# A change to a kernel

A Trainium2 kernel in Tile for eight cores. Each change is traced through the code before it is run; then its result is given, and at the end why.

## The inputs

From the reference program:

~~~python
D_MODEL = 1024
BATCH = 1
SEQ = 512
DEPTH = 2
CHUNK = 64
LEFT_CHUNKS = 8
BAND = (LEFT_CHUNKS + 1) * CHUNK
N_AB_LAYERS = (DEPTH + 1) // 2
N_C_LAYERS = DEPTH // 2
A_HEADS = 8
A_HEAD_DIM = 64
A_WIDTH = A_HEADS * A_HEAD_DIM
REL_CLIP = 128
B_HEADS = 8
B_HEAD_SIZE = 64
B_WIDTH = B_HEADS * B_HEAD_SIZE
W_LORA = 64
A_LORA = 64
G_LORA = 128
V_LORA = 32
DECAY_SCALE = 0.606531
GN_EPS = 64e-5
B_COLS = 3 * B_WIDTH + W_LORA + A_LORA + G_LORA
B_SPLITS = (B_WIDTH, 2 * B_WIDTH, 3 * B_WIDTH, 3 * B_WIDTH + W_LORA, 3 * B_WIDTH + W_LORA + A_LORA)
AB_IN_COLS = 3 * A_WIDTH + B_COLS
AB_MIX_WIDTH = A_WIDTH + B_WIDTH
D_RNN = 1280
C_BLOCKS = 10
C_BLOCK_W = D_RNN // C_BLOCKS
CONV_W = 4
RG_C = 8.0
D_FF = 2816
NORM_EPS = 1e-6
NEG_INF = -1e30
kernel_name = 'hybrid_chunked_attn_rwkv7_rglru_macaron'
_first_inputs = setup_float32
_narrow_inputs = setup_float32
~~~

The reference program's inputs, by name, type and shape, before any split over the cores:

~~~text
x: bfloat16 [1, 512, 1024]
norm_ffn: bfloat16 [2, 2, 1024]
ffn_w_gate: bfloat16 [2, 2, 1024, 2816]
ffn_w_up: bfloat16 [2, 2, 1024, 2816]
ffn_w_down: bfloat16 [2, 2, 2816, 1024]
norm_mix: bfloat16 [2, 1024]
ab_w_in: bfloat16 [1, 1024, 3328]
ab_w_out: bfloat16 [1, 1024, 1024]
att_rel_bias: bfloat16 [1, 8, 257]
rwkv_mu: bfloat16 [1, 1792]
rwkv_w0: bfloat16 [1, 512]
rwkv_w_up: bfloat16 [1, 64, 512]
rwkv_a0: bfloat16 [1, 512]
rwkv_a_up: bfloat16 [1, 64, 512]
rwkv_g_up: bfloat16 [1, 128, 512]
rwkv_k_k: bfloat16 [1, 512]
rwkv_k_a: bfloat16 [1, 512]
rwkv_r_k: bfloat16 [1, 8, 64]
rwkv_ln_w: bfloat16 [1, 512]
rwkv_ln_b: bfloat16 [1, 512]
rwkv_v0: bfloat16 [0, 512]
rwkv_v_down: bfloat16 [0, 512, 32]
rwkv_v_up: bfloat16 [0, 32, 512]
c_w_in: bfloat16 [1, 1024, 2560]
c_conv_w: bfloat16 [1, 4, 1280]
c_conv_b: bfloat16 [1, 1280]
c_wa: bfloat16 [1, 10, 128, 128]
c_ba: bfloat16 [1, 1280]
c_wx: bfloat16 [1, 10, 128, 128]
c_bx: bfloat16 [1, 1280]
c_lambda: bfloat16 [1, 1280]
c_w_out: bfloat16 [1, 1280, 1024]
norm_final: bfloat16 [1024]
~~~

## The kernel

This version passes the check below.

~~~python
import math
import concourse.bass as bass
from concourse import mybir
BF = mybir.dt.bfloat16
F32 = mybir.dt.float32
I32 = mybir.dt.int32
ALU = mybir.AluOpType
ACTF = mybir.ActivationFunctionType
AX = mybir.AxisListType
GROUPS = [list(range(8))]
CORES = ("core_a", "core_b", "hbm")
HT = 256
DECAY = 0.606531
MAGIC = 1597463007.0
NEG = -1e30
EPS_HI = 9.98377799987793e-07
GELU_C = 0.7978845608028654
def input_shard_spec():
    return {
        "ffn_w_gate": (None, None, None, CORES),
        "ffn_w_up": (None, None, None, CORES),
        "ffn_w_down": (None, None, CORES, None),
        "att_rel_bias": (None, CORES, None),
        "rwkv_w0": (None, CORES),
        "rwkv_w_up": (None, None, CORES),
        "rwkv_a0": (None, CORES),
        "rwkv_a_up": (None, None, CORES),
        "rwkv_g_up": (None, None, CORES),
        "rwkv_k_k": (None, CORES),
        "rwkv_k_a": (None, CORES),
        "rwkv_r_k": (None, CORES, None),
        "rwkv_ln_w": (None, CORES),
        "rwkv_ln_b": (None, CORES),
    }
def kernel(tc, ins, outs):
    nc = tc.nc
    V, S, P, PE, SP = nc.vector, nc.scalar, nc.gpsimd, nc.tensor, nc.sync
    out = outs[0]
    x = ins["x"]
    dbg = globals().get("DBG")
    from contextlib import ExitStack
    with ExitStack() as es:
        const = es.enter_context(tc.sbuf_pool(name="const", bufs=1))
        wts = es.enter_context(tc.sbuf_pool(name="wts", bufs=1))
        act = es.enter_context(tc.sbuf_pool(name="act", bufs=1))
        ps = es.enter_context(tc.psum_pool(name="ps", bufs=2))
        dram = es.enter_context(tc.tile_pool(name="dram", bufs=1, space=bass.MemoryType.DRAM))
        nps = [0]
        def bank(tag, shape, dt=F32):
            nps[0] += 1
            return ps.tile(shape, dt, tag=tag, name=f"ps{nps[0]}")
        pid = SP.partition_id()
        pidv = V.partition_id()
        wg, wu, wd = {}, {}, {}
        def load_ffn(f):
            l, i = divmod(f, 2)
            g = wts.tile([128, 8, 352], BF, tag="wg", name=f"wg{f}", bufs=3)
            u = wts.tile([128, 8, 352], BF, tag="wu", name=f"wu{f}", bufs=3)
            d = wts.tile([128, 3, 1024], BF, tag="wd", name=f"wd{f}", bufs=3)
            SP.dma_start(out=g[:], in_=ins["ffn_w_gate"][l, i].rearrange("(k p) c -> p k c", p=128))
            SP.dma_start(out=u[:], in_=ins["ffn_w_up"][l, i].rearrange("(k p) c -> p k c", p=128))
            SP.dma_start(out=d[:, 0:2, :], in_=ins["ffn_w_down"][l, i, 0:256].rearrange("(k p) c -> p k c", p=128))
            SP.dma_start(out=d[0:96, 2, :], in_=ins["ffn_w_down"][l, i, 256:352])
            wg[f], wu[f], wd[f] = g, u, d
        own = const.tile([64, 1024], BF, name="own")
        SP.dma_start(out=own[0:32, :], in_=x[0, bass.ds(pid * 32, 32), :])
        SP.dma_start(out=own[32:64, :], in_=x[0, bass.ds(pid * 32 + HT, 32), :])
        nrow = const.tile([56, 128], BF, name="nrow")
        S.dma_start(out=nrow[0:32, :], in_=ins["norm_ffn"].rearrange("a b (k p) -> (a b k) p", p=128))
        S.dma_start(out=nrow[32:48, :], in_=ins["norm_mix"].rearrange("a (k p) -> (a k) p", p=128))
        S.dma_start(out=nrow[48:56, :], in_=ins["norm_final"].rearrange("(k p) -> k p", p=128))
        load_ffn(0)
        prA = const.tile([16, 128], BF, name="prA")
        P.memset(prA[:], 0.0)
        prC = const.tile([16, 128], BF, name="prC")
        P.memset(prC[:], 0.0)
        h64 = pid * 64
        mu = ins["rwkv_mu"]
        def prow(r, c, n, src, rows=1):
            t, r = (prA, r) if r < 11 else (prC, r - 11)
            SP.dma_start(out=t[r:r + rows, c:c + n], in_=src)
        prow(0, 64, 64, mu[0:1, bass.ds(h64 + 1024, 64)])
        prow(1, 0, 64, mu[0:1, bass.ds(h64 + 512, 64)])
        prow(1, 64, 64, mu[0:1, bass.ds(h64, 64)])
        prow(2, 0, 128, mu[0, 1536:1792].rearrange("(a b) -> a b", a=2), 2)
        prow(4, 0, 64, ins["rwkv_w0"][:])
        prow(5, 0, 64, ins["rwkv_a0"][:])
        prow(6, 0, 64, ins["rwkv_k_k"][:])
        prow(7, 0, 64, ins["rwkv_k_a"][:])
        prow(8, 0, 64, ins["rwkv_r_k"][0])
        prow(9, 64, 64, ins["rwkv_ln_w"][:])
        prow(10, 64, 64, ins["rwkv_ln_b"][:])
        hrel = dram.tile([640], BF, name="hrel")
        rel = ins["att_rel_bias"]
        SP.dma_start(out=hrel[0:256], in_=rel[0, 0, 1:257])
        SP.dma_start(out=hrel[256:640].unsqueeze(1), in_=rel[0, 0, 256:257].unsqueeze(0).to_broadcast([384, 1]))
        mixw = wts.tile([128, 8192], BF, tag="mixw", name="mixw")
        wab = mixw[:, 0:5120].rearrange("p (k c) -> p k c", k=8)
        abin = ins["ab_w_in"]
        for n, base in ((0, 2048), (1, 1536), (4, 1024), (5, 2560), (8, 0), (9, 512)):
            SP.dma_start(
                out=wab[:, :, n * 64:(n + 1) * 64],
                in_=abin[0, :, bass.ds(h64 + base, 64)].rearrange("(k p) c -> p k c", p=128),
            )
        SP.dma_start(out=wab[:, :, 128:256], in_=abin[0, :, 3072:3200].rearrange("(k p) c -> p k c", p=128))
        SP.dma_start(out=wab[:, :, 384:512], in_=abin[0, :, 3200:3328].rearrange("(k p) c -> p k c", p=128))
        wz = wts.tile([128, 2, 64], BF, name="wz")
        P.memset(wz[:], 0.0)
        SP.dma_start(out=wz[0:64, 0, :], in_=ins["rwkv_w_up"][0])
        SP.dma_start(out=wz[64:128, 1, :], in_=ins["rwkv_a_up"][0])
        gup = wts.tile([128, 64], BF, name="gup")
        SP.dma_start(out=gup[:], in_=ins["rwkv_g_up"][0])
        wrev = const.tile([128, 512], BF, name="wrev")
        hap = hrel[0:128]
        SP.dma_start(out=wrev[:], in_=bass.AP(tensor=hap.tensor, offset=hap.offset, ap=[[1, 128], [1, 512]]))
        wo = mixw[:, 5120:6144]
        SP.dma_start(out=wo[0:64, :], in_=ins["ab_w_out"][0, bass.ds(h64, 64), :])
        SP.dma_start(out=wo[64:128, :], in_=ins["ab_w_out"][0, bass.ds(h64 + 512, 64), :])
        load_ffn(1)
        load_ffn(2)
        q4 = SP.snap(pid // 4)
        b2 = SP.snap(pid * 32 + 1024)
        b2f = SP.snap(q4 * 128 + 1024)
        b1 = SP.snap(pid * 128)
        prow(11, 0, 128, ins["c_conv_w"][0, :, bass.ds(b1, 128)], 4)
        prow(15, 0, 128, ins["c_conv_w"][0, :, bass.ds(b2f, 128)], 4)
        prow(19, 0, 128, ins["c_conv_b"][0:1, bass.ds(b1, 128)])
        prow(20, 0, 128, ins["c_conv_b"][0:1, bass.ds(b2f, 128)])
        prow(21, 0, 128, ins["c_ba"][0:1, bass.ds(b1, 128)])
        prow(22, 0, 128, ins["c_bx"][0:1, bass.ds(b1, 128)])
        prow(23, 0, 128, ins["c_lambda"][0:1, bass.ds(b1, 128)])
        prow(24, 0, 32, ins["c_ba"][0:1, bass.ds(b2, 32)])
        prow(24, 32, 32, ins["c_bx"][0:1, bass.ds(b2, 32)])
        prow(25, 0, 32, ins["c_lambda"][0:1, bass.ds(b2, 32)])
        wc = wts.tile([128, 8, 416], BF, name="wc")
        cin = ins["c_w_in"]
        def wcol(c, n, off):
            SP.dma_start(out=wc[:, :, c:c + n], in_=cin[0, :, bass.ds(off, n)].rearrange("(k p) c -> p k c", p=128))
        wcol(0, 128, pid * 128 + 1280)
        wcol(128, 128, q4 * 128 + 2304)
        wcol(256, 128, b1)
        wcol(384, 32, b2)
        wax = wts.tile([128, 2, 128], BF, name="wax")
        SP.dma_start(out=wax[:, 0, :], in_=ins["c_wa"][0, bass.ds(pid, 1)].rearrange("a c d -> (a c) d"))
        SP.dma_start(out=wax[:, 1, :], in_=ins["c_wx"][0, bass.ds(pid, 1)].rearrange("a c d -> (a c) d"))
        wax2f = wts.tile([128, 2, 128], BF, name="wax2f")
        SP.dma_start(out=wax2f[:, 0, :], in_=ins["c_wa"][0, bass.ds(q4 + 8, 1)].rearrange("a c d -> (a c) d"))
        SP.dma_start(out=wax2f[:, 1, :], in_=ins["c_wx"][0, bass.ds(q4 + 8, 1)].rearrange("a c d -> (a c) d"))
        wco = wts.tile([128, 2, 1024], BF, name="wco")
        SP.dma_start(out=wco[:, 0, :], in_=ins["c_w_out"][0, bass.ds(b1, 128), :])
        SP.dma_start(out=wco[0:32, 1, :], in_=ins["c_w_out"][0, bass.ds(b2, 32), :])
        load_ffn(3)
        ident = const.tile([128, 128], BF, name="ident")
        P.memset(ident[:], 1.0)
        P.affine_select(out=ident[:], in_=ident[:], compare_op=ALU.is_equal, fill=0.0, base=0,
                        pattern=[[-1, 128]], channel_multiplier=1)
        onesn = const.tile([128, 128], BF, name="onesn")
        V.memset(onesn[:], 1.0 / 1024)
        epsr = const.tile([1, 64], BF, name="epsr")
        V.memset(epsr[:, 0:32], EPS_HI)
        V.memset(epsr[:, 32:64], 1e-6 - EPS_HI)
        ones1 = const.tile([128, 128], BF, name="ones1")
        V.memset(ones1[:], 1.0)
        onesm = const.tile([128, 64], BF, name="onesm")
        V.memset(onesm[:], 1.0 / 64)
        gT = const.tile([128, 7, 8], F32, name="gT")
        pA = const.tile([128, 16], F32, name="pA")
        pC = const.tile([128, 16], F32, name="pC")
        omu = const.tile([128, 4], F32, name="omu")
        hb = const.tile([128, 8], F32, name="hb")
        biasc = const.tile([128, 4], F32, name="biasc")
        V.memset(biasc[:, 0:1], math.log(0.5))
        msk = const.tile([128, 5, 128], BF, name="msk")
        cmask = const.tile([128, 2, 64], BF, name="cmask")
        rst = const.tile([64, 4, 64], BF, name="rst")
        wb = const.tile([128, 512], BF, name="wb")
        lam = const.tile([128, 4, 2], F32, name="lam")
        cc = const.tile([128, 2, 2], F32, name="cc")
        sel = const.tile([128, 32], BF, name="sel")
        wax2 = wts.tile([128, 2, 32], BF, name="wax2")
        xr = [const.tile([128, 256], F32, name=f"xr{h}") for h in range(2)]
        def pc(r, lo=0, hi=128):
            return pA[lo:hi, r:r + 1] if r < 11 else pC[lo:hi, r - 11:r - 10]
        def setup_ab():
            for n, (val, strict, cm) in enumerate(((-1.0, True, 1), (-1.0, True, -1), (1.0, False, -1), (1.0, True, -1), (1.0, False, -1))):
                P.memset(msk[:, n, :], val)
                P.affine_select(out=msk[:, n, :], in_=msk[:, n, :], compare_op=ALU.is_gt if strict else ALU.is_ge,
                                fill=0.0, base=0, pattern=[[-cm, 128]], channel_multiplier=cm)
                if cm == 1:
                    P.memset(msk[64:128, n, 0:64], 0.0)
                else:
                    P.memset(msk[0:64, n, 64:128], 0.0)
            P.memset(cmask[:], 0.0)
            P.memset(cmask[0:64, 0, :], 1.0)
            P.memset(cmask[64:128, 1, :], 1.0)
            P.memset(rst[:], 1.0)
            P.memset(rst[:, :, 0:1], 0.0)
            P.memset(wrev[0:64, 0:64], NEG)
            V.tensor_copy(wb[:], wrev[:, ::-1])
            pp = bank("dn", [128, 16], BF)
            PE.transpose(pp[:], prA[:], ident[0:16, 0:16])
            V.tensor_copy(pA[:], pp[:])
            V.tensor_scalar(omu[:], pA[:, 0:4], -1.0, 1.0, ALU.mult, ALU.add)
            V.tensor_scalar_mul(hb[:, 0:2], pA[:, 4:6], 0.5)
            V.tensor_scalar_mul(hb[:, 5:6], pA[:, 7:8], 0.5)
            V.tensor_scalar(hb[:, 6:7], pA[:, 7:8], -0.5, 1.0, ALU.mult, ALU.add)
        def setup_c():
            pp = bank("dn", [128, 16], BF)
            PE.transpose(pp[:], prC[:], ident[0:16, 0:16])
            V.tensor_copy(pC[:], pp[:])
            V.tensor_scalar_mul(hb[:, 2:4], pC[:, 10:12], 0.5)
            V.tensor_scalar_mul(hb[:, 4:5], pC[:, 13:14], 0.5)
            for n, r in enumerate((12, 14)):
                V.tensor_copy(lam[:, 0, n:n + 1], pC[:, r:r + 1])
            S.activation(lam[:, 1, :], lam[:, 0, :], ACTF.Abs)
            S.activation(lam[:, 1, :], lam[:, 1, :], ACTF.Exp, scale=-1.0)
            S.activation(lam[:, 1, :], lam[:, 1, :], ACTF.Ln, bias=1.0)
            V.tensor_scalar(lam[:, 2, :], lam[:, 0, :], -1.0, 0.0, ALU.mult, ALU.max)
            V.tensor_add(lam[:, 1, :], lam[:, 1, :], lam[:, 2, :])
            V.tensor_scalar_mul(cc[:, 0, :], lam[:, 1, :], -8.0)
            V.tensor_scalar_mul(cc[:, 1, :], lam[:, 1, :], -4.0)
            q4v = V.snap((pidv % 4) * 32)
            V.tensor_copy(sel[:], ident[:, bass.ds(q4v, 32)])
            V.tensor_copy(wax2[:], wax2f[:, :, bass.ds(q4v, 32)])
        def rsqrt(y, m, t, q):
            V.tensor_scalar(y.bitcast(I32), m.bitcast(I32), -0.5, MAGIC, ALU.mult, ALU.add)
            V.tensor_mul(t, m, y)
            V.tensor_mul(t, t, y)
            V.tensor_scalar(q, t, 0.375, -1.25, ALU.mult, ALU.add)
            V.tensor_mul(q, q, t)
            V.scalar_tensor_tensor(y, q, 1.875, y, ALU.add, ALU.mult)
        def exchange(dst, src, stream, **pat):
            with tc.collective(replica_groups=GROUPS, shared_outs=[dst], sems=1, stream=stream) as c:
                (recv,) = c.sems
                inc = c.remote_dma_broadcast_einops(dst, src, remote_sem=recv, **pat)
                c.wait_inc(recv, inc, acquire=[dst], expected_ns=2200)
        def gather(h, src):
            dst = act.tile([128, 8, 256], BF, name=f"xn_{h}", bufs=2)
            exchange(dst[:], src[:], f"ag{h}", repeat="R p f -> S p R f")
            return dst
        def reduce_piece(h, p, snd, f):
            rv = act.tile([128, 8, 128], BF, name=f"rv_{h}{p}")
            exchange(rv[:], snd[:].rearrange("p s k t -> p s (k t)"), f"rs{h}{p}", rearrange="R p S f -> S p R f")
            t1 = act.tile([128, 4, 128], BF, name=f"ra_{h}")
            V.tensor_add(t1[:], rv[:, 0:4, :], rv[:, 4:8, :])
            t2 = act.tile([128, 2, 128], BF, name=f"rb_{h}")
            V.tensor_add(t2[:], t1[:, 0:2, :], t1[:, 2:4, :])
            t3 = act.tile([128, 128], F32, name=f"rc_{h}")
            V.tensor_add(t3[:], t2[:, 0, :], t2[:, 1, :])
            xs = xr[h][:, p * 128:(p + 1) * 128]
            V.scalar_tensor_tensor(xs, t3[:], f, xs, ALU.mult, ALU.add)
        def square(h, sq, xg, p, gi):
            c = slice(p * 128, (p + 1) * 128)
            S.activation(sq[:, c], xr[h][:, c], ACTF.Square)
            V.tensor_mul(xg[:, 4 * p:4 * p + 4, :], xr[h][:, c].rearrange("p (k t) -> p k t", k=4),
                         gT[:, gi, 4 * p:4 * p + 4].unsqueeze(2).to_broadcast([128, 4, 32]))
        def normed(h, sq, xg):
            mp = bank("dn", [128, 32])
            PE.matmul(mp[:], ones1[0:1, :], epsr[:, 0:32], start=True, stop=False)
            PE.matmul(mp[:], ones1[0:1, :], epsr[:, 32:64], start=False, stop=False)
            for k in range(8):
                PE.matmul(mp[:], onesn[:], sq[:, k * 32:(k + 1) * 32], start=False, stop=(k == 7))
            y = act.tile([128, 32], F32, name=f"rstd_{h}")
            ta = act.tile([128, 32], F32, name=f"rta_{h}")
            tb = act.tile([128, 32], F32, name=f"rtb_{h}")
            rsqrt(y[:], mp[:], ta[:], tb[:])
            xn = act.tile([128, 256], BF, name=f"xns_{h}")
            V.tensor_mul(xn[:].rearrange("p (k t) -> p k t", k=8), xg[:],
                         y[:].unsqueeze(1).to_broadcast([128, 8, 32]))
            return xn
        def normalise(h, gi):
            sq = act.tile([128, 256], BF, name=f"sq_{h}")
            xg = act.tile([128, 8, 32], F32, name=f"xg_{h}")
            return sq, xg
        def project_out(h, parts, f, gi, cost):
            sq, xg = normalise(h, gi)
            for p in range(2):
                snd = act.tile([128, 8, 4, 32], BF, name=f"snd_{h}{p}")
                for k2 in range(2):
                    o = bank("dn", [128, 2, 256])
                    for q in range(2):
                        ko = 4 * p + 2 * k2 + q
                        for n, (w, r) in enumerate(parts):
                            PE.matmul(o[:, q, :], w(ko), r, start=(n == 0), stop=(n == len(parts) - 1))
                    S.copy(snd[:, :, 2 * k2:2 * k2 + 2, :].rearrange("p s k t -> p k s t"),
                           o[:].rearrange("p k (s t) -> p k s t", s=8))
                reduce_piece(h, p, snd, f)
                square(h, sq, xg, p, gi)
                yield cost / 2, (0.0 if p == 0 else 4.6)
            xn = normed(h, sq, xg)
            yield 0.4, 0.0
            return xn
        def rhs_of(xnv, k):
            return xnv[:].rearrange("p r (k t) -> p r k t", k=8)[:, :, k, :]
        MT = (128, 128, 96)
        def ffn(f, h, xnv, gi):
            hT = act.tile([128, 3, 256], BF, name=f"hT_{h}")
            for m in range(3):
                w = MT[m]
                gu = bank("gu", [128, 2, 256])
                for i, wm in enumerate((wg[f], wu[f])):
                    for k in range(8):
                        PE.matmul(gu[0:w, i, :], wm[:, k, m * 128:m * 128 + w], rhs_of(xnv, k), start=(k == 0), stop=(k == 7))
                th = act.tile([128, 256], F32, name=f"sth_{h}", bufs=2)
                S.activation(th[0:w], gu[0:w, 0, :], ACTF.Tanh, scale=0.5)
                s = act.tile([128, 256], F32, name=f"sil_{h}", bufs=2)
                V.scalar_tensor_tensor(s[0:w], th[0:w], 1.0, gu[0:w, 0, :], ALU.add, ALU.mult)
                V.tensor_mul(hT[0:w, m, :], s[0:w], gu[0:w, 1, :])
                yield 2.1, (0.0 if m < 2 else 1.2)
            return (yield from project_out(h, [
                (lambda ko, m=m: wd[f][0:MT[m], m, ko * 128:(ko + 1) * 128], hT[0:MT[m], m, :]) for m in range(3)],
                0.25, gi, 3.2))
        raw = const.tile([128, 4, 513], BF, name="raw")
        V.memset(raw[:, :, 0:1], 0.0)
        kTa = const.tile([64, 512], BF, name="kTa")
        vnat = const.tile([128, 4, 128], BF, name="vnat")
        st0 = const.tile([64, 64], BF, name="st0")
        V.memset(st0[:], 0.0)
        state = [st0]
        MU = (1, 2, 0, 3)
        def proj(xnv, w, o, c, n):
            for k in range(8):
                PE.matmul(o, w[:, k, c:c + n], rhs_of(xnv, k), start=(k == 0), stop=(k == 7))
        def mixer_ab(h, xnv, gi):
            t0 = h * HT
            hi = slice(64, 128)
            sh = []
            for i in range(2):
                o = bank("gu", [128, 2, 256])
                for q in range(2):
                    proj(xnv, wab, o[:, q, :], (2 * i + q) * 128, 128)
                S.copy(raw[:, 2 * i:2 * i + 2, 1 + t0:1 + t0 + HT], o[:])
                for q in range(2):
                    n = 2 * i + q
                    m = MU[n]
                    prev = raw[:, n, t0:t0 + HT]
                    sc = act.tile([128, 256], BF, name=f"sc{n}")
                    S.mul(sc[:], o[:, q, :], omu[:, m:m + 1])
                    if n == 0:
                        kS = act.tile([64, 256], BF, name="kS")
                        V.scalar_tensor_tensor(kS[:], prev[0:64], pc(m, 0, 64), sc[0:64], ALU.mult, ALU.add)
                        rS = act.tile([64, 256], BF, name="rS")
                        V.scalar_tensor_tensor(rS[:], prev[64:128], pc(m, 64, 128), sc[64:128], ALU.mult, ALU.add)
                        sh.append(None)
                    else:
                        s = act.tile([128, 256], BF, name=f"sh{n}", bufs=2)
                        V.scalar_tensor_tensor(s[:], prev, pc(m), sc[:], ALU.mult, ALU.add)
                        sh.append(s)
                if i == 0:
                    S.activation(sh[1][0:64], sh[1][0:64], ACTF.Tanh)
                    sqk = act.tile([64, 256], BF, name="sqk")
                    S.activation(sqk[:], kS[:], ACTF.Square, scale=pc(6, 0, 64))
                yield 2.1, 0.0
            _, l4, v2, gd = sh
            zp = bank("dn", [64, 2, 256])
            PE.matmul(zp[:, 0, :], wz[:, 0, :], l4[:])
            PE.matmul(zp[:, 1, :], wz[:, 1, :], l4[:])
            thw = act.tile([64, 256], F32, name="thw")
            S.activation(thw[:], zp[:, 0, :], ACTF.Tanh, bias=hb[0:64, 0:1], scale=0.5)
            tha = act.tile([64, 256], F32, name="tha")
            S.activation(tha[:], zp[:, 1, :], ACTF.Tanh, bias=hb[0:64, 1:2], scale=0.5)
            ss = bank("dn", [64, 256])
            PE.matmul(ss[:], ones1[0:64, 0:64], sqk[:])
            lw = act.tile([64, 256], F32, name="lw")
            V.tensor_scalar(lw[:], thw[:], -0.5 * DECAY, -0.5 * DECAY, ALU.mult, ALU.add)
            L = act.tile([64, 256], F32, name="L")
            V.tensor_tensor_scan(L[:], rst[:].rearrange("p a b -> p (a b)"), lw[:], 0.0, ALU.mult, ALU.add)
            G = act.tile([64, 4, 65], F32, name="G", bufs=2)
            V.memset(G[:, :, 0:1], 1.0)
            S.activation(G[:, :, 1:65], L[:].rearrange("p (c t) -> p c t", c=4), ACTF.Exp)
            gi_ = act.tile([64, 256], F32, name="gi")
            S.activation(gi_[:], L[:], ACTF.Exp, scale=-1.0, bias=biasc[0:64, 0:1])
            ssm = act.tile([64, 256], F32, name="ssm")
            V.tensor_scalar_max(ssm[:], ss[:], 1e-24)
            yield 0.5, 0.0
            o = bank("gu", [128, 256])
            proj(xnv, wab, o[:], 512, 128)
            qT = act.tile([64, 256], BF, name="qT")
            S.mul(qT[:], o[0:64], 0.125)
            S.copy(kTa[:, t0:t0 + HT], o[64:128])
            tp = bank("gu", [128, 2, 128], BF)
            for j in range(2):
                PE.transpose(tp[:, j, :], v2[:, j * 128:(j + 1) * 128], ident[:])
            S.copy(vnat[:, 2 * h:2 * h + 2, :], tp[:])
            S.activation(gd[:], gd[:], ACTF.Tanh, scale=0.5)
            V.tensor_scalar(gd[:], gd[:], 0.5, 0.5, ALU.mult, ALU.add)
            yield 1.2, 3.0
            rn = act.tile([64, 256], F32, name="rn")
            rt = act.tile([64, 2, 256], F32, name="rt")
            rsqrt(rn[:], ssm[:], rt[:, 0, :], rt[:, 1, :])
            kk = act.tile([64, 256], F32, name="kk")
            V.scalar_tensor_tensor(kk[:], kS[:], pc(6, 0, 64), rn[:], ALU.mult, ALU.mult)
            m1 = act.tile([64, 256], F32, name="m1")
            V.tensor_scalar(m1[:], tha[:], hb[0:64, 5:6], hb[0:64, 6:7], ALU.mult, ALU.add)
            kp = act.tile([64, 256], F32, name="kp")
            V.tensor_mul(kp[:], kS[:], m1[:])
            ab = act.tile([64, 2, 256], BF, name="ab", bufs=2)
            c4 = "p (c t) -> p c t"
            V.tensor_mul(ab[:, 0, :].rearrange(c4, c=4), kk[:].rearrange(c4, c=4), G[:, :, 0:64])
            V.tensor_mul(ab[:, 1, :].rearrange(c4, c=4), rS[:].rearrange(c4, c=4), G[:, :, 1:65])
            bk = act.tile([64, 2, 256], BF, name="bk", bufs=2)
            V.scalar_tensor_tensor(kk[:], tha[:], 1.0, kk[:], ALU.add, ALU.mult)
            V.tensor_mul(bk[:, 0, :], kk[:], gi_[:])
            V.scalar_tensor_tensor(bk[:, 1, :], kp[:], 2.0, gi_[:], ALU.mult, ALU.mult)
            rk = act.tile([64, 256], BF, name="rk")
            V.scalar_tensor_tensor(rk[:], rS[:], pc(8, 0, 64), kp[:], ALU.mult, ALU.mult)
            oT = act.tile([128, 256], BF, name="oT", bufs=2)
            bon = act.tile([128, 256], F32, name="bon", bufs=2)
            def attention(j):
                jt = 2 * h + j
                nk = 128 * (jt + 1)
                sp_ = bank("gu", [128, 512])
                PE.matmul(sp_[:, 0:nk], qT[:, j * 128:(j + 1) * 128], kTa[:, 0:nk], start=True, stop=False)
                PE.matmul(sp_[:, 0:nk], ident[:], wb[:, 384 - 128 * jt:512], start=False, stop=True)
                nm = act.tile([128, 1], F32, name=f"nm{j}")
                V.tensor_reduce(nm[:], sp_[:, 0:nk], AX.X, ALU.max, negate=True)
                pe_ = act.tile([128, 512], BF, name=f"pexp{j}")
                sm = act.tile([128, 1], F32, name=f"sm{j}")
                S.activation(pe_[:, 0:nk], sp_[:, 0:nk], ACTF.Exp, bias=nm[:], accum_out=sm[:])
                ri = act.tile([128, 1], F32, name=f"ri{j}")
                V.reciprocal(ri[:], sm[:])
                V.tensor_scalar_mul(pe_[:, 0:nk], pe_[:, 0:nk], ri[:])
                yield 0.4, 0
                tp = bank("gu", [128, 4, 128], BF)
                for kt in range(jt + 1):
                    PE.transpose(tp[:, kt, :], pe_[:, kt * 128:(kt + 1) * 128], ident[:])
                pt = act.tile([128, 4, 128], BF, name=f"pt{j}")
                S.copy(pt[:, 0:jt + 1, :], tp[:, 0:jt + 1, :])
                yield 0.3, 0
                op = bank("gu", [64, 128])
                for kt in range(jt + 1):
                    PE.matmul(op[:], vnat[:, kt, 0:64], pt[:, kt, :], start=(kt == 0), stop=(kt == jt))
                S.copy(oT[0:64, j * 128:(j + 1) * 128], op[:])
                yield 0.3, 0
            cores = {}
            def core(j):
                tag = f"c{j}"
                sl = slice(j * 128, (j + 1) * 128)
                vn = vnat[:, 2 * h + j, 64:128]
                e = bank(tag, [128, 3, 128])
                PE.matmul(e[:, 0, :], ab[:, 0, sl], bk[:, 0, sl])
                PE.matmul(e[:, 1:3, :], bk[:, 0, sl], ab[:, :, sl])
                E_ = act.tile([128, 3, 128], BF, name=f"E{j}")
                V.tensor_mul(E_[:], e[:], msk[:, 0:3, :])
                a = bank(tag, [128, 2, 128])
                PE.matmul(a[:], bk[:, 1, sl], ab[:, :, sl])
                A_ = act.tile([128, 2, 128], BF, name=f"A{j}")
                V.tensor_mul(A_[:], a[:], msk[:, 3:5, :])
                X = act.tile([128, 128], BF, name=f"X{j}", bufs=2)
                V.tensor_add(X[:], E_[:, 1, :], ident[:])
                yield 0.4, 0
                Y = act.tile([128, 2, 64], BF, name=f"Y{j}")
                b2_ = act.tile([128, 2, 2, 64], BF, name=f"b2{j}")
                D = E_
                for lv in range(5):
                    d2 = bank(tag, [128, 2, 128])
                    PE.matmul(d2[:, 0, :], D[:, 1, :], D[:, 0, :])
                    if lv < 4:
                        PE.matmul(d2[:, 1, :], D[:, 0, :], D[:, 1, :])
                    Dn = act.tile([128, 2, 128], BF, name=f"D{j}", bufs=2)
                    w = 2 if lv < 4 else 1
                    S.copy(Dn[:, 0:w, :], d2[:, 0:w, :])
                    yield 0.15, 0
                    if lv == 1:
                        tn = bank(tag, [128, 3, 64], BF)
                        PE.transpose(tn[:, 0, :], ab[:, 0, sl], ident[0:64, 0:64])
                        PE.transpose(tn[:, 1, :], bk[:, 0, sl], ident[0:64, 0:64])
                        PE.transpose(tn[:, 2, :], bk[:, 1, sl], ident[0:64, 0:64])
                        V.tensor_mul(b2_[:], tn[:, 1:3, :].unsqueeze(2).to_broadcast([128, 2, 2, 64]),
                                     cmask[:].unsqueeze(1).to_broadcast([128, 2, 2, 64]))
                        S.copy(Y[:, 0, :], tn[:, 0, :])
                    if lv == 2:
                        yp = bank(tag, [128, 64])
                        PE.matmul(yp[:], A_[:, 0, :], vn)
                        V.tensor_copy(Y[:, 1, :], yp[:])
                    xp = bank(tag, [128, 128])
                    PE.matmul(xp[:], Dn[:, 0, :], X[:])
                    Xn = act.tile([128, 128], BF, name=f"X{j}", bufs=2)
                    V.tensor_add(Xn[:], xp[:], X[:])
                    X, D = Xn, Dn
                    yield 0.15, 0
                hp = bank(tag, [128, 128])
                PE.matmul(hp[:], X[:], Y[:].rearrange("p a b -> p (a b)"))
                HB = act.tile([128, 128], BF, name=f"HB{j}")
                V.tensor_scalar_mul(HB[:], hp[:], -1.0)
                yield 0.1, 0
                rm = bank(tag, [64, 256])
                PE.matmul(rm[:, 0:128], HB[:, 0:64], E_[:, 2, :])
                PE.matmul(rm[:, 128:256], HB[:, 0:64], b2_[:, 0, :, :])
                rho = act.tile([64, 128], BF, name=f"rho{j}")
                V.tensor_add(rho[:], rm[:, 0:128], ab[:, 1, sl])
                M = act.tile([64, 2, 64], BF, name=f"M{j}")
                V.tensor_add(M[:], rm[:, 128:256].rearrange("p (a b) -> p a b", a=2),
                             ident[0:64, 0:64].unsqueeze(1).to_broadcast([64, 2, 64]))
                yield 0.2, 0
                cores[j] = (vn, HB, E_, A_, b2_, rho, M)
            gens = [core(0), core(1), attention(0), attention(1)]
            bp = bank("dn", [128, 256])
            PE.matmul(bp[64:128], ones1[0:64, 0:64], rk[:])
            V.tensor_mul(bon[64:128], bp[64:128], v2[64:128])
            S.activation(bon[64:128], bon[64:128], ACTF.Identity, bias=pc(10, 64, 128))
            yield 0.1, 2.0
            while done["core"] < h:
                yield 0.0, 0.5
            while gens:
                tot = 0
                for g in list(gens):
                    try:
                        tot += next(g)[0]
                    except StopIteration:
                        gens.remove(g)
                yield tot, 0.7
            done["core"] = h + 1
            while done["ab"] < h:
                yield 0.0, 0.5
            oS = act.tile([128, 256], BF, name="oS")
            for j in range(2):
                vn, HB, E_, A_, b2_, rho, M = cores[j]
                oc = bank("c0", [128, 128])
                PE.matmul(oc[hi], HB[:, 64:128], E_[:, 2, :], start=True, stop=False, skip_group_check=True)
                PE.matmul(oc[hi], vn, A_[:, 1, :], start=False, stop=False, skip_group_check=True)
                for c in range(2):
                    sp2 = bank("c1", [64, 64])
                    PE.matmul(sp2[:], b2_[:, 1, c, :], vn, start=True, stop=False)
                    PE.matmul(sp2[:], b2_[:, 0, c, :], HB[:, 64:128], start=False, stop=False)
                    PE.matmul(sp2[:], M[:, c, :], state[0][:], start=False, stop=True)
                    PE.matmul(oc[64:128, c * 64:(c + 1) * 64], state[0][:], rho[:, c * 64:(c + 1) * 64],
                              start=False, stop=(c == 1), skip_group_check=True)
                    sn = act.tile([64, 64], BF, name="state", bufs=2)
                    V.tensor_scalar_mul(sn[:], sp2[:], G[:, 2 * j + c, 64:65])
                    state[0] = sn
                    yield 0.2, 0.4
                S.copy(oS[hi, j * 128:(j + 1) * 128], oc[hi])
            done["ab"] = h + 1
            mn = bank("c0", [128, 256])
            PE.matmul(mn[hi], onesm[hi, :], oS[hi])
            ocn = act.tile([128, 256], BF, name="ocn")
            V.tensor_sub(ocn[hi], oS[hi], mn[hi])
            osq = act.tile([128, 256], BF, name="osq")
            S.activation(osq[hi], ocn[hi], ACTF.Square)
            yield 0.15, 1.0
            vr = bank("c0", [128, 256])
            PE.matmul(vr[hi], onesm[hi, :], osq[hi])
            gps = bank("c1", [128, 256])
            PE.matmul(gps[hi], gup[:], gd[:])
            lv_ = act.tile([128, 256], F32, name="lvar")
            V.tensor_scalar_add(lv_[hi], vr[hi], 64e-5)
            on = act.tile([128, 256], F32, name="on")
            gt = act.tile([128, 2, 256], F32, name="gt")
            rsqrt(on[hi], lv_[hi], gt[hi, 0, :], gt[hi, 1, :])
            V.tensor_mul(on[hi], ocn[hi], on[hi])
            V.scalar_tensor_tensor(on[hi], on[hi], pc(9, 64, 128), bon[hi], ALU.mult, ALU.add)
            V.tensor_mul(oT[hi], on[hi], gps[hi])
            yield 0.3, 3.5
            return (yield from project_out(h, [(lambda ko: wo[:, ko * 128:(ko + 1) * 128], oT[:])], 1.0, gi, 1.1))
        xb = const.tile([128, 2, 515], BF, name="xb")
        V.memset(xb[:, :, 0:3], 0.0)
        hs = [const.tile([128, 512], F32, name="hs1"), const.tile([32, 512], F32, name="hs2")]
        def mixer_c(h, xnv, gi):
            t0 = h * HT
            o = bank("c0", [128, 2, 256])
            xc = []
            for n in range(2):
                proj(xnv, wc, o[:, n, :], n * 128, 128)
                S.copy(xb[:, n, 3 + t0:3 + t0 + HT], o[:, n, :])
                cv = act.tile([128, 256], F32, tag=("lw", "L")[n], name=f"cv{n}")
                wr = 11 + 4 * n
                V.tensor_scalar(cv[:], xb[:, n, t0 + 3:t0 + 3 + HT], pc(wr + 3), pc(19 + n), ALU.mult, ALU.add)
                for j in range(2):
                    V.scalar_tensor_tensor(cv[:], xb[:, n, t0 + j:t0 + j + HT], pc(wr + j), cv[:], ALU.mult, ALU.add)
                xcb = act.tile([128, 256], BF, name=f"xc{n}")
                V.scalar_tensor_tensor(xcb[:], xb[:, n, t0 + 2:t0 + 2 + HT], pc(wr + 2), cv[:], ALU.mult, ALU.add)
                xc.append(xcb)
                yield 1.05, 0.0
            gate = bank("c1", [128, 2, 256])
            ge = []
            for n, (c, w) in enumerate(((256, 128), (384, 32))):
                proj(xnv, wc, gate[0:w, n, :], c, w)
                yield 1.05, 0.0
            ga = bank("c0", [128, 2, 256])
            PE.matmul(ga[:, 0, :], wax[:, 0, :], xc[0][:])
            PE.matmul(ga[:, 1, :], wax[:, 1, :], xc[0][:])
            gb = bank("c1", [64, 2, 256])
            PE.matmul(gb[:, 0, :], wax2[:].rearrange("p a b -> p (a b)"), xc[1][:])
            PE.matmul(gb[0:32, 1, :], sel[:], xc[1][:])
            thr = act.tile([128, 256], F32, tag="ssm", name="thr")
            S.activation(thr[:], ga[:, 0, :], ACTF.Tanh, scale=0.5, bias=hb[:, 2:3])
            th2 = act.tile([64, 256], F32, tag="kk", name="th2")
            S.activation(th2[:], gb[:, 0, :], ACTF.Tanh, scale=0.5, bias=hb[0:64, 4:5])
            thi = act.tile([128, 256], F32, tag="rn", name="thi")
            S.activation(thi[:], ga[:, 1, :], ACTF.Tanh, scale=0.5, bias=hb[:, 3:4])
            thi2 = act.tile([32, 256], F32, tag="m1", name="thi2")
            S.copy(thi2[:], th2[32:64])
            for n, w in ((0, 128), (1, 32)):
                g = gate[0:w, n, :]
                s = act.tile([128, 256], F32, tag=("thw", "tha")[n], name=f"gs{n}")
                S.activation(s[0:w], g, ACTF.Square)
                V.tensor_scalar(s[0:w], s[0:w], 0.044715, 1.0, ALU.mult, ALU.add)
                V.tensor_mul(s[0:w], s[0:w], g)
                S.activation(s[0:w], s[0:w], ACTF.Tanh, scale=GELU_C)
                V.scalar_tensor_tensor(s[0:w], s[0:w], 1.0, g, ALU.add, ALU.mult)
                ge.append(s)
            yield 0.6, 0.0
            while done["c"] < h:
                yield 0.0, 0.5
            outs_ = []
            for n, (p, tr, ti, xs, gl) in enumerate(((128, thr, thi, xc[0][:], ge[0]), (32, th2, thi2, gb[0:32, 1, :], ge[1]))):
                a = act.tile([128, 256], F32, tag=("kp", "bon")[n], name=f"a{n}", bufs=(1, 2)[n])
                S.activation(a[0:p], tr[0:p], ACTF.Exp, scale=cc[0:p, 1, n:n + 1], bias=cc[0:p, 1, n:n + 1])
                a2 = act.tile([128, 256], F32, tag=("gi", "lvar")[n], name=f"a2{n}")
                S.activation(a2[0:p], tr[0:p], ACTF.Exp, scale=cc[0:p, 0, n:n + 1], bias=cc[0:p, 0, n:n + 1])
                V.tensor_scalar(a2[0:p], a2[0:p], -1.0, 1.0, ALU.mult, ALU.add)
                V.tensor_scalar_max(a2[0:p], a2[0:p], 0.0)
                y = act.tile([128, 256], F32, tag=("on", "G")[n], name=f"sy{n}", bufs=(1, 2)[n])
                st = act.tile([128, 2, 256], F32, tag=("gt", "rt")[n], name=f"st{n}")
                rsqrt(y[0:p], a2[0:p], st[0:p, 0, :], st[0:p, 1, :])
                V.tensor_mul(y[0:p], y[0:p], a2[0:p])
                b = act.tile([128, 256], F32, tag=("cb0", "cb1")[n], name=f"b{n}")
                V.scalar_tensor_tensor(b[0:p], ti[0:p], 1.0, xs, ALU.add, ALU.mult)
                V.scalar_tensor_tensor(b[0:p], b[0:p], 0.25, y[0:p], ALU.mult, ALU.mult)
                hh = hs[n]
                V.tensor_tensor_scan(hh[0:p, t0:t0 + HT], a[0:p], b[0:p],
                                     0.0 if h == 0 else hh[0:p, t0 - 1:t0], ALU.mult, ALU.add)
                yo = act.tile([128, 256], BF, name=f"y{n}")
                V.tensor_mul(yo[0:p], hh[0:p, t0:t0 + HT], gl[0:p])
                outs_.append(yo)
            done["c"] = h + 1
            yield 0.0, 8.0
            return (yield from project_out(h, [
                (lambda ko: wco[:, 0, ko * 128:(ko + 1) * 128], outs_[0][:]),
                (lambda ko: wco[0:32, 1, ko * 128:(ko + 1) * 128], outs_[1][0:32])], 1.0, gi, 2.1))
        done = {"ab": 0, "c": 0, "core": 0}
        def first(h):
            if h == 0:
                ot = bank("gu", [128, 8, 64], BF)
                for k in range(8):
                    PE.transpose(ot[:, k, :], own[:, k * 128:(k + 1) * 128], ident[0:64, 0:64])
                for i in range(2):
                    V.tensor_copy(xr[i][:].rearrange("p (k t) -> p k t", k=8), ot[:, :, i * 32:(i + 1) * 32])
                gp = bank("gu", [128, 64], BF)
                PE.transpose(gp[:, 0:56], nrow[:], ident[0:56, 0:56])
                V.tensor_copy(gT[:].rearrange("p a b -> p (a b)"), gp[:, 0:56])
            sq, xg = normalise(h, 0)
            for p in range(2):
                square(h, sq, xg, p, 0)
            xn = normed(h, sq, xg)
            yield 0.5, 0.0
            return xn
        def net(h):
            xn = yield from first(h)
            for stage, gi in ((0, 4), ("ab", 1), (1, 2), (2, 5), ("c", 3), (3, 6)):
                cur = gather(h, xn)
                yield 0.0, 4.0
                if stage == "ab":
                    if h == 0:
                        setup_ab()
                    xn = yield from mixer_ab(h, cur, gi)
                elif stage == "c":
                    if h == 0:
                        setup_c()
                    xn = yield from mixer_c(h, cur, gi)
                else:
                    xn = yield from ffn(stage, h, cur, gi)
            tp = bank("dn", [32, 8, 128], BF)
            for k in range(8):
                PE.transpose(tp[:, k, :], xn[:, k * 32:(k + 1) * 32], ident[:])
            fo = act.tile([32, 1024], BF, name="fo")
            V.tensor_copy(fo[:], tp[:].rearrange("p k f -> p (k f)"))
            fa = wts.tile([128, 8, 1024], BF, tag="mixw", name="fa")[0:32]
            exchange(fa[:], fo[:], f"ag{h}", repeat="R p f -> S p R f")
            SP.dma_start(out=out[0, h * HT:(h + 1) * HT, :].rearrange("(r p) f -> p r f", p=32), in_=fa[:])
        threads = [net(0), net(1)]
        ready = [0.0, 0.1]
        now = 0.0
        while threads:
            i = min(range(len(threads)), key=lambda n: ready[n])
            try:
                pe, lat = next(threads[i])
            except StopIteration:
                del threads[i], ready[i]
                continue
            now = max(now, ready[i]) + pe
            ready[i] = now + lat
~~~

## The check

Each version is built for the chip and then run in the instruction-level simulator with its race detector on. The run must end, and the outputs must be finite and agree with the reference within bounds. A version can fail by a data race, a semaphore race, a deadlock, NaN or inf, wrong values, a read of memory that it has not written, or a refusal by the build. The simulator fills memory that was never written with NaN and refuses most reads of bytes that still belong to an earlier tile. Tile gives a tile its slot at its first write; tiles of one tag take their slots in the order in which the code first writes them, while other ready work may be reordered; a deadlock over slots is found when the kernel is built. The race detector takes semaphore waits and drains, with what follows from them, as order. Queue order serves between TensorE's matmuls and transposes, except in the row-tile case below; on another engine it does not order a compute instruction's write after an earlier compute instruction's read, whatever the distance. It also counts as data races, when nothing orders them, two engines on one PSUM bank and 32-partition quadrant, reads included; two matmuls from different row tiles of one tiling mode into one bank and quadrant; and two Pool instructions in which different Q7 cores both read or both write the same 16 partitions, the cores being counted from each operand's start partition. A wait on an engine's compute instruction covers its earlier compute instructions. Most reads of SBUF or PSUM bytes last written under another tensor's name are refused, padding included.

## Change 1, to the kernel above

~~~diff
--- before.py
+++ after.py
@@ -238,9 +238,11 @@
             dst = act.tile([128, 8, 256], BF, name=f"xn_{h}", bufs=2)
             exchange(dst[:], src[:], f"ag{h}", repeat="R p f -> S p R f")
             return dst
-        def reduce_piece(h, p, snd, f):
+        def scatter_piece(h, p, snd):
             rv = act.tile([128, 8, 128], BF, name=f"rv_{h}{p}")
             exchange(rv[:], snd[:].rearrange("p s k t -> p s (k t)"), f"rs{h}{p}", rearrange="R p S f -> S p R f")
+            return rv
+        def reduce_piece(h, p, rv, f):
             t1 = act.tile([128, 4, 128], BF, name=f"ra_{h}")
             V.tensor_add(t1[:], rv[:, 0:4, :], rv[:, 4:8, :])
             t2 = act.tile([128, 2, 128], BF, name=f"rb_{h}")
@@ -274,6 +276,7 @@
             return sq, xg
         def project_out(h, parts, f, gi, cost):
             sq, xg = normalise(h, gi)
+            rvs = []
             for p in range(2):
                 snd = act.tile([128, 8, 4, 32], BF, name=f"snd_{h}{p}")
                 for k2 in range(2):
@@ -284,11 +287,14 @@
                             PE.matmul(o[:, q, :], w(ko), r, start=(n == 0), stop=(n == len(parts) - 1))
                     S.copy(snd[:, :, 2 * k2:2 * k2 + 2, :].rearrange("p s k t -> p k s t"),
                            o[:].rearrange("p k (s t) -> p k s t", s=8))
-                reduce_piece(h, p, snd, f)
+                rvs.append(scatter_piece(h, p, snd))
+                yield cost / 2, (0.0 if p == 0 else max(0.0, 2.9 - cost / 2))
+            for p in range(2):
+                reduce_piece(h, p, rvs[p], f)
                 square(h, sq, xg, p, gi)
-                yield cost / 2, (0.0 if p == 0 else 4.6)
+                yield 0.0, (min(1.6, cost / 2) if p == 0 else 1.5)
             xn = normed(h, sq, xg)
-            yield 0.4, 0.0
+            yield 0.4, 1.7
             return xn
         def rhs_of(xnv, k):
             return xnv[:].rearrange("p r (k t) -> p r k t", k=8)[:, :, k, :]
@@ -361,6 +367,7 @@
             S.activation(tha[:], zp[:, 1, :], ACTF.Tanh, bias=hb[0:64, 1:2], scale=0.5)
             ss = bank("dn", [64, 256])
             PE.matmul(ss[:], ones1[0:64, 0:64], sqk[:])
+            yield 0.4, 0.9
             lw = act.tile([64, 256], F32, name="lw")
             V.tensor_scalar(lw[:], thw[:], -0.5 * DECAY, -0.5 * DECAY, ALU.mult, ALU.add)
             L = act.tile([64, 256], F32, name="L")
@@ -372,7 +379,7 @@
             S.activation(gi_[:], L[:], ACTF.Exp, scale=-1.0, bias=biasc[0:64, 0:1])
             ssm = act.tile([64, 256], F32, name="ssm")
             V.tensor_scalar_max(ssm[:], ss[:], 1e-24)
-            yield 0.5, 0.0
+            yield 0.0, 0.0
             o = bank("gu", [128, 256])
             proj(xnv, wab, o[:], 512, 128)
             qT = act.tile([64, 256], BF, name="qT")
@@ -384,12 +391,13 @@
             S.copy(vnat[:, 2 * h:2 * h + 2, :], tp[:])
             S.activation(gd[:], gd[:], ACTF.Tanh, scale=0.5)
             V.tensor_scalar(gd[:], gd[:], 0.5, 0.5, ALU.mult, ALU.add)
-            yield 1.2, 3.0
+            yield 1.2, 0.0
             rn = act.tile([64, 256], F32, name="rn")
             rt = act.tile([64, 2, 256], F32, name="rt")
             rsqrt(rn[:], ssm[:], rt[:, 0, :], rt[:, 1, :])
             kk = act.tile([64, 256], F32, name="kk")
             V.scalar_tensor_tensor(kk[:], kS[:], pc(6, 0, 64), rn[:], ALU.mult, ALU.mult)
+            yield 0.0, 2.0
             m1 = act.tile([64, 256], F32, name="m1")
             V.tensor_scalar(m1[:], tha[:], hb[0:64, 5:6], hb[0:64, 6:7], ALU.mult, ALU.add)
             kp = act.tile([64, 256], F32, name="kp")
@@ -398,6 +406,7 @@
             c4 = "p (c t) -> p c t"
             V.tensor_mul(ab[:, 0, :].rearrange(c4, c=4), kk[:].rearrange(c4, c=4), G[:, :, 0:64])
             V.tensor_mul(ab[:, 1, :].rearrange(c4, c=4), rS[:].rearrange(c4, c=4), G[:, :, 1:65])
+            yield 0.0, 1.4
             bk = act.tile([64, 2, 256], BF, name="bk", bufs=2)
             V.scalar_tensor_tensor(kk[:], tha[:], 1.0, kk[:], ALU.add, ALU.mult)
             V.tensor_mul(bk[:, 0, :], kk[:], gi_[:])
@@ -499,7 +508,7 @@
             PE.matmul(bp[64:128], ones1[0:64, 0:64], rk[:])
             V.tensor_mul(bon[64:128], bp[64:128], v2[64:128])
             S.activation(bon[64:128], bon[64:128], ACTF.Identity, bias=pc(10, 64, 128))
-            yield 0.1, 2.0
+            yield 0.1, 1.5
             while done["core"] < h:
                 yield 0.0, 0.5
             while gens:
@@ -510,7 +519,6 @@
                     except StopIteration:
                         gens.remove(g)
                 yield tot, 0.7
-            done["core"] = h + 1
             while done["ab"] < h:
                 yield 0.0, 0.5
             oS = act.tile([128, 256], BF, name="oS")
@@ -532,6 +540,7 @@
                     yield 0.2, 0.4
                 S.copy(oS[hi, j * 128:(j + 1) * 128], oc[hi])
             done["ab"] = h + 1
+            done["core"] = h + 1
             mn = bank("c0", [128, 256])
             PE.matmul(mn[hi], onesm[hi, :], oS[hi])
             ocn = act.tile([128, 256], BF, name="ocn")
@@ -644,13 +653,13 @@
             for p in range(2):
                 square(h, sq, xg, p, 0)
             xn = normed(h, sq, xg)
-            yield 0.5, 0.0
+            yield 0.5, 1.7
             return xn
         def net(h):
             xn = yield from first(h)
             for stage, gi in ((0, 4), ("ab", 1), (1, 2), (2, 5), ("c", 3), (3, 6)):
                 cur = gather(h, xn)
-                yield 0.0, 4.0
+                yield 0.0, 2.4
                 if stage == "ab":
                     if h == 0:
                         setup_ab()
@@ -669,15 +678,18 @@
             fa = wts.tile([128, 8, 1024], BF, tag="mixw", name="fa")[0:32]
             exchange(fa[:], fo[:], f"ag{h}", repeat="R p f -> S p R f")
             SP.dma_start(out=out[0, h * HT:(h + 1) * HT, :].rearrange("(r p) f -> p r f", p=32), in_=fa[:])
-        threads = [net(0), net(1)]
-        ready = [0.0, 0.1]
+        threads = {0: net(0), 1: net(1)}
+        ready = {0: 0.0, 1: 0.1}
         now = 0.0
-        while threads:
-            i = min(range(len(threads)), key=lambda n: ready[n])
-            try:
-                pe, lat = next(threads[i])
-            except StopIteration:
-                del threads[i], ready[i]
-                continue
-            now = max(now, ready[i]) + pe
-            ready[i] = now + lat
+        with tc.manual_schedule(engines={mybir.EngineType.PE, mybir.EngineType.Activation, mybir.EngineType.DVE}):
+            while threads:
+                first_ready = max(now, min(ready.values()))
+                i = min(n for n in threads if ready[n] <= first_ready)
+                now = max(now, ready[i])
+                try:
+                    pe, lat = next(threads[i])
+                except StopIteration:
+                    del threads[i], ready[i]
+                    continue
+                now += pe
+                ready[i] = now + lat
~~~

### Trace

1. The diff, in order.
- `reduce_piece` is split: `scatter_piece` makes `rv_{h}{p}` and exchanges; `reduce_piece` takes `rv`.
- `project_out` keeps `rvs`, sends both pieces, then reduces both; yields change.
- `mixer_ab`: new yields after `ss`, after the first `kk` and after `ab`; costs elsewhere change.
- `done["core"] = h + 1` moves below the state loop.
- Latencies in `first` and `net` change.
- The driver uses dicts, picks the lowest ready thread, and runs under `tc.manual_schedule` for PE, Activation and DVE.

2. The split. `rv` is written by the exchange under its own name, then read by `V.tensor_add(t1[:], rv[:, 0:4, :], ...)`. The tags are `rv_00`, `rv_01`, `rv_10`, `rv_11`, one slot each, so holding both pieces takes no slot twice. Streams `rs{h}{p}` are unchanged. `snd_{h}0` and `snd_{h}1` are separate too. Both pieces of `sq` and `xg` are written by the two `square` calls before `normed`. No operand or shape changes, and no byte of SBUF is added.

3. The new risk is the fixed order. If three engines keep program order, a tile whose slot is freed only by a reader printed later on the same engine would block for ever. Most `mixer_ab` tiles (`kS`, `rS`, `thw`, `kk`, `kp`, `rk`, `qT`) have one slot shared by both threads. So the question is whether thread 1 writes one before thread 0's last reader in emission order. The driver is deterministic, so it can be run by hand.

4. Start. T0 `first`: now 0.5, ready 2.2. T1: now 1.0, ready 2.7. Gathers: T0 ready 4.6, T1 5.1. T0's three FFN pieces run 4.6 to 10.9, because among the threads that are ready the lowest index wins; T0 ready 12.1. T1 piece 0 ends at 13.0. T0's two output pieces end at 16.2, ready 17.5. T1 piece 1 ends at 18.3; T0 reduces; T1 piece 2 ends at 20.4; T0 reaches its second gather at 25.3, ready 27.7. T1 then has sent both pieces and reduces one at 26.5.

5. T0 enters `mixer_ab` at 27.7: two projections to 31.9, then `zp` and `ss` to 32.3, ready 33.2. Here `ss` stays in a `dn` bank across a yield. Can the other thread exhaust `dn`? Thread 1 runs its second reduce at 32.3, with no bank. T0 reads `ss` at 33.2, and T1's `mp` comes after, at 34.4. In T1's own pass, `ss` is held from 46.0 to 46.9 while T0 runs core rounds, which use `c0`, `c1` and `gu`. Even a foreign `dn` tile would find the second slot, since `zp` is read by `thw` and `tha` before the yield.

6. T0 continues: `lw`, `G`, `gi` at 33.2; query projection to 34.4; `rn`, `kk`, ready 36.4; `kp` and `ab` at 36.4; `bk`, `rk`, `bp` at 37.8, ending 37.9, ready 39.4. T1 gathers at 36.5 and is ready at 38.9. Its first write of `kS` and `rS` is therefore at 38.9, after `rk` (the last read of `rS`) at 37.8. The tight margin, 1.1, is enough: emission order is all that counts, not real time.

7. T1 overlaps T0's cores. Its `thw`, `tha` come at 44.7 or later; T0's last `tha` reader was at 37.8. `qT` is rewritten at 47.2; both T0 attention generators read it in their first round, at 41.0. `G`, `ab`, `bk`, `oT`, `bon` and `sh{n}` have two slots: T0 holds one and T1 takes the other. `vnat` and `kTa` are written in disjoint halves.

8. The moved `done["core"]`. T1 finishes `bon` at 52.2 and polls `yield 0.0, 0.5`. T0's 14 rounds end near 59.1 and the four state steps near 61.5. Only then does T1 start `core`, so `E{j}`, `A{j}`, `b2{j}`, `HB{j}`, `rho{j}`, `M{j}`, which T0's state loop reads late, are not rewritten before those reads. Under the old place, T1 could have written `E0` in order ahead of T0's `oc`. The same move keeps T1 off `c0` while `oc` crosses its yields. Does polling stall the driver? T0 never waits on T1 here and T1's ready time rises by 0.5, so the loop ends.

9. T0's tail after the flag: `mn`, `vr` and `gps` are each read inside their own segment. `oS`, `ocn`, `on`, `gt` and `lvar` are used again by T1 only after its own rounds and at least its first two state steps; T0 last reads `on` about 62.7. Inside a core, `D{j}` and `X{j}` need at most two live tiles, which is their `bufs`.

10. `mixer_c` reuses `lw`, `ssm`, `thw`, `kk`, `G`, `on` and holds `o`, `gate` across yields. T0's yields there have latency 0.0 up to the scan, and T0 wins whenever both are ready, so T1 cannot enter between them. T0 reaches it near 115; T1's mixer tail was issued near 90 to 96 and its projection near 103. T0 then waits 8.0 with `y0`, `y1` live. T1, then still in its FFN stages 1 and 2, would need to reach its own scan within that window; it lags by far more. These later times are rounded, but the margin is tens of units.

11. Remaining orders. `load_ffn(3)` waits for the slot of layer 0, whose last readers are T1's first FFN, emitted early; the SP queue is not in the manual set. `fa` takes the slot of `mixw` after T1's AB output, also long before. PSUM conflicts: two live tiles never share a bank, and the matmuls within each tile are unchanged, so no row-tile pair within a tile is new. The Trainium skill says PE writes land in issue order, which still serves the accumulation groups.

12. Values. Yields alter only emission order; each thread's arithmetic is the same. `state[0]` is advanced by T0 four times before T1, guarded by `done["ab"]`; the RG-LRU carry is guarded by `done["c"]`. Where `wait_inc` is placed is not printed.

13. Weighing. No uncovered read, missing wait or cross-thread slot cycle was found. The riskiest new access is T1's first writes to the one-slot AB tiles under fixed order, closed by the 38.9 against 37.8 emission times and, for the core tiles, by the moved `done["core"] = h + 1`. A pass is forecast, with deadlock the leading alternative.

Verdict before the run: it passes the check (chance of passing: 86 in 100).

### Result

The version passed the check.

## Why change 1 passed

A near version deadlocked:

~~~text
concourse.bass_interp.DeadlockException: Deadlock detected!
Tile E1_1145 (needed by I-1146, InstTensorTensor from kernel.py::453) is waiting for a slot of tag 'E1' (without tag= or offset=, a tile's tag is its name) of pool 'act' (bufs=1); all of that tag's slots are held by E1_849.
Tile ps82_1175 (needed by I-1176, InstMatmult from kernel.py::533) is waiting for a slot of tag 'c1' of pool 'ps' (bufs=2); all of that tag's slots are held by ps78_1142, ps79_1147.
If the tiles on a line above must be live at the same time, raise bufs= for their tag or give some of them another tag.
[cut]
~~~

From that version to this one:

~~~diff
--- before.py
+++ after.py
@@ -520,5 +520,4 @@
                         gens.remove(g)
                 yield tot, 0.7
-            done["core"] = h + 1
             while done["ab"] < h:
                 yield 0.0, 0.5
@@ -542,4 +541,5 @@
                 S.copy(oS[hi, j * 128:(j + 1) * 128], oc[hi])
             done["ab"] = h + 1
+            done["core"] = h + 1
             mn = bank("c0", [128, 256])
             PE.matmul(mn[hi], onesm[hi, :], oS[hi])
~~~

The weak place is the handover between threads. `tc.manual_schedule` is given PE, Activation and DVE; the message is consistent with these engines keeping the emitted order, though the builder's code is not printed. The `E{j}` tiles have one slot, and T0's state loop still reads `E_[:, 2, :]` of core 1 when it reaches j = 1.

`done["core"] = h + 1` now follows that loop, so T1's `core` is emitted only after T0's last reads of those tiles and after its last `sp2`.

In the near version the flag rose before the loop. Recounted, T1's first round would fall after T0's first state step. The message fits: `E1_1145` waits for `E1_849`, whose release needs T0's j = 1 `oc` matmul. `ps82_1175` is likely T0's next `sp2`, because after `ps78` and `ps79`, likely T1's `e` and `a` of core 1, come two attention banks. `ps78` and `ps79` fill `c1`. They cannot be freed before the blocked `E1` multiply, and T0's j = 1 `oc` stands behind `sp2` on PE. This is a build-time cycle; no program reaches a chip.

The trace in hindsight. Step 8 decided it, and the moved flag that it names is the right line. Its "T1 could have written `E0` in order ahead of T0's `oc`" is false: the flag's resume also emits j = 0's `oc` read of `E0`, so the blocked tile is `E1`. It named `c0`; the blocked bank tag was `c1`.

Step 9's "T0 last reads `on` about 62.7" should be 63.25. Step 5 has T1's `ss` held until 46.9, but T0's round runs to 47.2, so `ss` is read at 47.2; that round takes no `dn` bank, so the conclusion stands. Step 10's "T0 reaches it near 115" should be 118.55, and "its projection near 103" should be 95.1 to 96.2; its conclusion survives.

Step 12 left `wait_inc` open. By default it executes nothing and holds no engine; this core's later accesses to the `acquire=` buffers wait for the count. The pass settles the build-time slot doubts.

To carry over. When a change pins engine order across interleaved generators, check that the flag admitting the next generator is set so that the generator's first write of each one-slot tile is emitted after the last reader of that tile's earlier holder. A shared bank tag joins the cycle where the readers that would free its banks stand behind such a blocked write; the passing version still first-writes `vr` and `gps` in `c0` and `c1` after the flag.
